# A change to a kernel

A Trainium2 kernel in raw Bass. Each change is traced through the code before it is run; then its result is given, and at the end why.

## The inputs

From the reference program:

~~~python
D_MODEL = 2048
BATCH = 1
SEQ = 256
DEPTH = 1
HEAD_DIM = 128
N_HEADS_FOX = 8
N_HEADS_MOBA = 8
WIDTH_FOX = N_HEADS_FOX * HEAD_DIM
WIDTH_MOBA = N_HEADS_MOBA * HEAD_DIM
FOX_Q_BLOCK = 128
MOBA_BLOCK = 256
MOBA_TOPK = 3
MOBA_Q_CHUNK = 16
D_FF = -(-(8 * D_MODEL) // (3 * 256)) * 256
ROPE_THETA = 10000.0
RMS_EPS = 1e-6
IN_COLS = 3 * WIDTH_FOX + 3 * WIDTH_MOBA + N_HEADS_FOX + 2 * D_MODEL
kernel_name = "hybrid_fox_moba_gated_swiglu"
_drawn_inputs = setup_inputs
def setup_inputs(seed: int = 0) -> dict:
    key = jax.random.key(seed)
    ks = jax.random.split(key, 12)
    f32 = jnp.float32
    def nrm(k, shape, fan_in):
        return jax.random.normal(k, shape, f32) * (fan_in ** -0.5)
    x = jax.random.normal(ks[0], (BATCH, SEQ, D_MODEL), f32)
    norm_mix = 1.0 + 0.02 * jax.random.normal(ks[1], (DEPTH, D_MODEL), f32)
    w_in = nrm(ks[2], (DEPTH, D_MODEL, IN_COLS), D_MODEL)
    b_forget = (jnp.linspace(1.0, 5.0, N_HEADS_FOX, dtype=f32)[None, :]
                + 0.1 * jax.random.normal(ks[3], (DEPTH, N_HEADS_FOX), f32))
    w_o_fox = nrm(ks[4], (DEPTH, WIDTH_FOX, D_MODEL), WIDTH_FOX)
    w_o_moba = nrm(ks[5], (DEPTH, WIDTH_MOBA, D_MODEL), WIDTH_MOBA)
    w_out = nrm(ks[6], (DEPTH, D_MODEL, D_MODEL), D_MODEL)
    norm_ffn = 1.0 + 0.02 * jax.random.normal(ks[7], (DEPTH, D_MODEL), f32)
    w_gate_up = nrm(ks[8], (DEPTH, D_MODEL, 2 * D_FF), D_MODEL)
    w_down = nrm(ks[9], (DEPTH, D_FF, D_MODEL), D_FF)
    norm_final = 1.0 + 0.02 * jax.random.normal(ks[10], (D_MODEL,), f32)
    return {"x": x, "norm_mix": norm_mix, "w_in": w_in, "b_forget": b_forget,
            "w_o_fox": w_o_fox, "w_o_moba": w_o_moba, "w_out": w_out,
            "norm_ffn": norm_ffn, "w_gate_up": w_gate_up, "w_down": w_down,
            "norm_final": norm_final}
def setup_inputs(seed=0):
    import zlib
    import numpy as np
    out = dict(_drawn_inputs(seed))
    spreads = {}
    factors = {'norm_mix': 7.118, 'norm_ffn': 3.903, 'norm_final': 2.864}
    for name, (base, spread) in spreads.items():
        noise = np.random.default_rng([zlib.crc32(name.encode()), seed]).standard_normal(out[name].shape)
        drawn = base * np.exp(spread * noise) if base else spread * noise
        out[name] = __import__('jax').numpy.asarray(drawn.astype(out[name].dtype))
    for name, factor in factors.items():
        out[name] = (out[name] * factor).astype(out[name].dtype)
    return out
~~~

## The kernel

This version passes the check below. Parts that the changes do not touch are left out, as marked.

~~~python
from contextlib import ExitStack
import concourse.bass as bass
from concourse import mybir
F32 = mybir.dt.float32
F32R = mybir.dt.float32r
ALU = mybir.AluOpType
ACT = mybir.ActivationFunctionType
AX = mybir.AxisListType
P = 128
TOKENS = 256
TT = TOKENS // P
D = 2048
HEAD = 128
HEADS = 8
WIDTH = HEADS * HEAD
D_FF = 5632
EPS = 1e-6
SCALE = float(HEAD) ** -0.5
MASKED = -1e30
COLS = 512
CHUNK_KT = 2
RING = 4
KT = D // P
FF_KT = D_FF // P
BLOCK_KT = COLS // P
IN_STEPS = KT // CHUNK_KT
O_STEPS = HEADS // CHUNK_KT
FF_STEPS = FF_KT // CHUNK_KT
GROUP_HEADS = COLS // HEAD
HALVES = HEADS // GROUP_HEADS
OUT_GROUPS = D // COLS
FF_GROUPS = D_FF // COLS
K_G, Q_G, V_G, GATE0_G, GATE1_G = range(5)
# ... lines 34 to 38 left out
C_FF = C_OUT + OUT_GROUPS * IN_STEPS
C_DOWN = C_FF + FF_GROUPS * 2 * IN_STEPS
CHUNKS = C_DOWN + OUT_GROUPS * FF_STEPS
PAIR_G = {K_G: (2, 1, 0), Q_G: (1, 2, 1), V_G: (0, 2, 1), GATE0_G: (1, 2, 2), GATE1_G: (0, 2, 2)}
PAIRS = (1, 0)
U_MERGE = 2 * PASSES + 1
# ... lines 45 to 50 stand in the diff
        self.number = i * per + base
        self.slot = base % RING
        self.use = i * (per // RING) + base // RING
        self.early = isinstance(self.number, int) and self.number < RING
def columns(i, start=0):
    return bass.ds(i * COLS + start, COLS)
def build(nc, x, norm_mix, w_in, b_forget, w_o_fox, w_o_moba, w_out, norm_ffn, w_gate_up, w_down,
          norm_final, rope_cos, rope_sin, out):
    x_rows = x.rearrange("b (t p) n -> p (b t) n", p=P)
    out_rows = out.rearrange("b (t p) n -> p (b t) n", p=P)
# ... lines 61 to 64 left out
    F_COL = 3 * WIDTH * 2
    GATE_COL = F_COL + HEADS
    with ExitStack() as ctx:
        sem = lambda name: ctx.enter_context(nc.semaphore(name))
        psum = lambda name, shape: ctx.enter_context(nc.psum_tensor(name, shape, F32))
        base = (nc.sbuf_base + 63) // 64 * 64
        at = [base]
        def place(name, shape, dtype=F32, offset=None):
            size = 4
            for n in shape[1:]:
                size *= n
            size = (size + 31) // 32 * 32
            if offset is None:
                offset = at[0]
                at[0] += size
            t = nc.alloc_sbuf_tensor_at(name, shape, dtype, offset=offset)
            return t, offset + size
        weight_raw, _ = place("weight_raw", [P, RING, CHUNK_KT, COLS])
        weight_high, _ = place("weight_high", [P, RING, CHUNK_KT, COLS], F32R)
        weight_low, _ = place("weight_low", [P, RING, CHUNK_KT, COLS], F32R)
        rows, _ = place("rows", [P, TT, D])
        second = at[0]
        o_high, _ = place("o_high", [P, 2 * HEADS, TOKENS], F32R)
        o_low, _ = place("o_low", [P, 2 * HEADS, TOKENS], F32R)
        x2_high, end = place("x2_high", [P, KT, TOKENS], F32R, offset=second)
        x2_low, end = place("x2_low", [P, KT, TOKENS], F32R, offset=end)
        scaled_rows, end = place("scaled_rows", [P, TT, D], offset=second)
        first = at[0]
        x_high, _ = place("x_high", [P, KT, TOKENS], F32R)
        x_low, _ = place("x_low", [P, KT, TOKENS], F32R)
        y_high, end = place("y_high", [P, KT, TOKENS], F32R, offset=first)
        y_low, end = place("y_low", [P, KT, TOKENS], F32R, offset=end)
        gates, _ = place("gates", [P, 2, TT, D])
        k_rows, _ = place("k_rows", [P, TT, COLS])
        q_rows, _ = place("q_rows", [P, TT, COLS])
        v_high, _ = place("v_high", [P, TT, COLS], F32R)
        v_low, _ = place("v_low", [P, TT, COLS], F32R)
        rope_a, _ = place("rope_a", [P, TT, COLS])
        rope_b, _ = place("rope_b", [P, TT, COLS])
        qk_high, _ = place("qk_high", [P, 2, TOKENS], F32R)
        qk_low, _ = place("qk_low", [P, 2, TOKENS], F32R)
        logits, _ = place("logits", [P, 3 * P])
        probs, _ = place("probs", [P, 3 * P])
        p_high, _ = place("p_high", [P, 3 * P], F32R)
        p_low, _ = place("p_low", [P, 3 * P], F32R)
        h_high, end = place("h_high", [P, FF_KT, TOKENS], F32R, offset=first)
        h_low, end = place("h_low", [P, FF_KT, TOKENS], F32R, offset=end)
        merge_a, end = place("merge_a", [P, TT, COLS], offset=end)
        merge_b, end = place("merge_b", [P, TT, COLS], offset=end)
        at[0] = max(at[0], end)
        identity, _ = place("identity", [P, P])
        causal, _ = place("causal", [P, 3 * P])
        up_to, _ = place("up_to", [P, 2 * P], F32R)
        gain_rows, _ = place("gain_rows", [KT, 2, P])
        gains, _ = place("gains", [P, 2, KT])
        w_forget, _ = place("w_forget", [P, KT, HEADS])
        w_forget_high, _ = place("w_forget_high", [P, KT, HEADS], F32R)
        w_forget_low, _ = place("w_forget_low", [P, KT, HEADS], F32R)
# ... lines 123 to 137 stand in the diff
        row_sum, _ = place("row_sum", [P, TT])
        row_sum_inv, _ = place("row_sum_inv", [P, TT])
        ones, _ = place("ones", [P, 2 * P])
        merge = (merge_a, merge_b)
        merge_y, silu, hidden_rows = k_rows, merge_a, merge_b
        final_gain, _ = place("final_gain", [P, D], offset=second + 4 * TT * D)
        acc = [psum(f"acc{n}", [P, TT, COLS]) for n in range(2)]
        turn2 = psum("turn2", [P, 2, COLS])
# ... lines 146 to 152 stand in the diff
        x_landed = [sem(f"x_landed{n}") for n in range(OUT_GROUPS)]
        stored = sem("stored")
        raw_landed = [sem(f"raw_landed{n}") for n in range(RING)]
        raw_free = sem("raw_free")
        high_ready = sem("high_ready")
        chunk_used = sem("chunk_used")
        evacuated = [sem(f"evacuated{n}") for n in range(3)]
        zeroed, consts = sem("zeroed"), sem("consts")
# ... lines 161 to 167 stand in the diff
        forget_vec, forget_act = sem("forget_vec"), sem("forget_act")
        decay_rounded, decay_split = sem("decay_rounded"), sem("decay_split")
        decay_summed, decay_ready = sem("decay_summed"), sem("decay_ready")
        rope_vec = sem("rope_vec")
        qk_in_psum, qk_rounded, qk_split = sem("qk_in_psum"), sem("qk_rounded"), sem("qk_split")
        v_rounded = sem("v_rounded")
        scores_in_psum, scores_masked = sem("scores_in_psum"), sem("scores_masked")
        row_max_ready, exp_done = sem("row_max_ready"), sem("exp_done")
        row_sum_inverted, probs_ready = sem("row_sum_inverted"), sem("probs_ready")
        p_in_psum, p_rounded, p_split = sem("p_in_psum"), sem("p_rounded"), sem("p_split")
        o_in_psum, o_rounded, o_split = sem("o_in_psum"), sem("o_rounded"), sem("o_split")
# ... lines 179 to 185 stand in the diff
        def pair_use(g, it):
            pair, per, n = PAIR_G[g]
            return pair, it * per + n
        block = ctx.enter_context(nc.Block())
        @block.sync
        def _(sp):
            for b in range(OUT_GROUPS):
                piece = slice(b * COLS, (b + 1) * COLS)
# ... lines 194 to 216 left out
            with sp.Fori(1, FF_GROUPS + 1) as n_1:
                for c in range(2 * IN_STEPS):
                    load(Chunk(n_1 - 1, 2 * IN_STEPS, C_FF + c),
                         w_ff_c[c % IN_STEPS][:, :, columns(n_1, D_FF * (c // IN_STEPS) - COLS)])
            with sp.Fori(1, OUT_GROUPS // 2 + 1) as i_1:
# ... lines 222 to 235 stand in the diff
            pool.wait_ge(zeroed, 3)
            pool.affine_select(out=identity[:, :], in_=identity[:, :], compare_op=ALU.not_equal, fill=1.0,
                               base=0, pattern=[[-1, P]], channel_multiplier=1).then_inc(consts, 1)
            for n in (0, 2):
                own = causal[:, n * P:(n + 1) * P]
                pool.affine_select(out=own, in_=own, compare_op=ALU.is_ge, fill=MASKED,
# ... lines 242 to 252 stand in the diff
            act.dma_start(bias_forget[:, :], b_forget.broadcast_to([P, HEADS])).then_inc(small_landed, 16)
# ... lines 254 to 261 stand in the diff
                    act.wait_ge(chunk_used, chunk.number - RING + 1)
                act.activation(weight_high[:, chunk.slot, :, :], weight_raw[:, chunk.slot, :, :], ACT.Copy)\
                   .then_inc(high_ready, 1)
            def round_block(dst, kt, scales, number):
                act.wait_ge(block_turned, number + 1)
                if scales is None:
                    act.activation(dst[:, bass.ds(kt, BLOCK_KT), :],
                                   turn[:, :, :].rearrange("p a (j n) -> p (a j) n", n=TOKENS), ACT.Copy)\
                       .then_inc(block_rounded, 1)
                    return
                for j in range(BLOCK_KT):
# ... lines 273 to 303 stand in the diff
            act.activation(forget[:, 4, :, :], forget[:, 3, :, :], ACT.Ln, bias=1.0).then_inc(forget_act, 1)
            act.wait_ge(rstd_ready, 1)
            def take_out(dst, g, it, half, branch, scales):
                pair, use = pair_use(g, it)
                act.wait_ge(chunk_used, Chunk(half, HALF_STEPS, HALVES * branch * HALF_STEPS
                                              + (g + 1) * IN_STEPS - 1).number + 1)
                for t in range(TT):
                    last = act.activation(dst[:, t, :], acc[pair][:, t, :], ACT.Copy, scale=scales[:, t:t + 1])
                last.then_inc(v_rounded if g == V_G else evacuated[pair], 1)
            def take_out_gate(g, it, half, branch):
                pair, _ = pair_use(g, it)
                act.wait_ge(chunk_used, Chunk(half, HALF_STEPS, HALVES * branch * HALF_STEPS
                                              + (g + 1) * IN_STEPS - 1).number + 1)
                for t in range(TT):
                    last = act.activation(gates[:, branch, t, bass.ds(half * 2 * COLS + COLS * (g - GATE0_G), COLS)],
                                          acc[pair][:, t, :], ACT.Copy, scale=rstd[:, 0, t:t + 1])
                last.then_inc(evacuated[pair], 1)
            for branch in range(2):
                with act.Fori(0, HALVES) as half:
                    it = half + HALVES * branch
                    for s in range(HALF_STEPS):
                        if branch == 0 and s == IN_STEPS - 1:
# ... lines 326 to 335 stand in the diff
                            if at_step == VALUES:
                                act.wait_ge(o_in_psum, head + 1)
                                act.activation(o_high[:, bass.ds(head, 1), :],
                                               ps_o[:, 0:TOKENS].unsqueeze(1), ACT.Copy).then_inc(o_rounded, 1)
# ... lines 340 to 343 left out
                            if at_step == SCORES:
# ... lines 345 to 347 left out
                                act.activation(probs[:, P:3 * P], logits[:, P:3 * P], ACT.Exp,
                                               bias=row_max_neg[:, 1:2], accum_out=row_sum[:, 1:2])\
                                   .then_inc(exp_done, 1)
# ... lines 351 to 356 stand in the diff
            def merge_steps(n, first):
                for s in range(2 * O_STEPS):
# ... lines 359 to 364 left out
                    if s == 2 and not first:
                        round_block(y_high, (n - 1) * BLOCK_KT, None, n + B_MERGE - 1)
                    round_chunk(Chunk(n, 2 * O_STEPS, C_MERGE + s + RING))
# ... lines 368 to 383 stand in the diff
                        if n == 0:
                            round_block(y_high, (OUT_GROUPS - 1) * BLOCK_KT, None, B_OUT - 1)
# ... lines 386 to 392 stand in the diff
                    if s == 0 and first:
                        root(1)
# ... lines 395 to 399 left out
                    if s == IN_STEPS - 1:
                        if first:
                            act.wait_ge(rstd_ready, 2)
                        act.wait_ge(chunk_used, Chunk(n, 2 * IN_STEPS, C_FF + s).number + 1)
                        for t in range(TT):
                            last = act.activation(silu[:, t, :], acc[PAIRS[0]][:, t, :], ACT.Silu,
                                                  scale=rstd[:, 1, t:t + 1])
                        last.then_inc(evacuated[PAIRS[0]], 1)
                    round_chunk(Chunk(n, 2 * IN_STEPS, C_FF + s + RING))
# ... lines 409 to 430 stand in the diff
                dve.wait_ge(high_ready, chunk.number + 1)
                dve.tensor_tensor(weight_low[:, chunk.slot, :, :], weight_raw[:, chunk.slot, :, :],
                                  weight_high[:, chunk.slot, :, :].bitcast(F32), ALU.subtract)\
                   .then_inc(raw_free, 1)
            def rest_of_block(high, low, kt, scales, number):
                dve.wait_ge(block_rounded, number + 1)
                if scales is None:
                    dve.tensor_tensor(low[:, bass.ds(kt, BLOCK_KT), :],
                                      turn[:, :, :].rearrange("p a (j n) -> p (a j) n", n=TOKENS),
                                      high[:, bass.ds(kt, BLOCK_KT), :].bitcast(F32), ALU.subtract)\
                       .then_inc(block_split, 1)
                    return
                for j in range(BLOCK_KT):
                    last = dve.scalar_tensor_tensor(
                        out=low[:, kt + j, :], in0=turn[:, j // 2, (j % 2) * TOKENS:(j % 2 + 1) * TOKENS],
# ... lines 446 to 456 stand in the diff
                dve.wait_ge(norm_act, n + 1)
                dve.reciprocal(y0, root_v).then_inc(norm_vec, 1)
                dve.wait_ge(norm_vec, 4 * n + 2)
                dve.tensor_tensor(t1, y0, y0, ALU.mult).then_inc(norm_vec, 1)
                dve.wait_ge(norm_vec, 4 * n + 3)
# ... lines 462 to 491 stand in the diff
                dve.scalar_tensor_tensor(out=forget[:, 0, t, :], in0=ps_forget[:, t, :], scalar=rstd[:, 0, t:t + 1],
                                         in1=bias_forget[:, :], op0=ALU.mult, op1=ALU.add)\
                   .then_inc((forget_vec, evacuated[0])[t], 1)
            dve.wait_ge(forget_vec, 1)
            dve.wait_ge(evacuated[0], 1)
            dve.tensor_scalar(forget[:, 2, :, :], forget[:, 0, :, :], -1.0, None, ALU.mult).then_inc(forget_vec, 1)
# ... lines 498 to 503 stand in the diff
                                     in1=forget[:, 4, :, :].rearrange("p t h -> p (t h)"),
                                     op0=ALU.max, op1=ALU.add).then_inc(forget_vec, 1)
            for kq in range(2):
                for t in range(TT):
                    for cs in range(2):
                        scale = rstd[:, 0, t:t + 1] if kq == 0 else rstd_q[:, t:t + 1]
# ... lines 510 to 513 left out
            def rotate(dst, g, it, half, branch, kq, turn_no):
                pair, use = pair_use(g, it)
# ... lines 516 to 522 left out
                done = half * 6 + 8 + 3 * turn_no
# ... lines 524 to 528 left out
            for branch in range(2):
                with dve.Fori(0, HALVES) as half:
                    it = half + HALVES * branch
                    for s in range(HALF_STEPS):
# ... lines 533 to 538 left out
                        if branch == 0 and s == IN_STEPS + 1:
                            dve.wait_ge(decay_summed, it + 1)
# ... lines 541 to 543 left out
                            dve.wait_ge(decay_ready, it + 1)
                        if branch == 1 and s == IN_STEPS - 1:
# ... lines 546 to 559 stand in the diff
                            if at_step == VALUES:
                                dve.wait_ge(o_rounded, head + 1)
# ... lines 562 to 588 left out
                            if at_step == SCORES + 1:
                                dve.wait_ge(exp_done, head + 1)
                                dve.reciprocal(row_sum_inv[:, :], row_sum[:, :]).then_inc(row_sum_inverted, 1)
                                dve.wait_ge(row_sum_inverted, head + 1)
# ... lines 593 to 598 stand in the diff
                    if s == 2 and not first:
                        rest_of_block(y_high, y_low, (n - 1) * BLOCK_KT, None, n + B_MERGE - 1)
                    for branch, dst in enumerate(merge):
                        if s == (branch + 1) * O_STEPS - 1:
                            pair = PAIRS[branch]
                            dve.wait_ge(chunk_used, Chunk(n, 2 * O_STEPS, C_MERGE + s).number + 1)
# ... lines 605 to 607 left out
                    if s == 2 * O_STEPS - 1:
                        for pair in PAIRS:
                            dve.wait_ge(evacuated[pair], n + U_MERGE + 1)
                        dve.tensor_tensor(merge_y[:, :, :], merge[0][:, :, :], merge[1][:, :, :], ALU.add)\
                           .then_inc(merged, 1)
                    rest_of_chunk(Chunk(n, 2 * O_STEPS, C_MERGE + s + RING))
# ... lines 614 to 628 stand in the diff
                        if n == 0:
                            rest_of_block(y_high, y_low, (OUT_GROUPS - 1) * BLOCK_KT, None, B_OUT - 1)
# ... lines 631 to 635 left out
            def ff_steps(n, first):
                for s in range(2 * IN_STEPS):
# ... lines 638 to 644 left out
                    if s == 2 * IN_STEPS - 1:
# ... lines 646 to 651 left out
                        last.then_inc(evacuated[PAIRS[1]], 1)
                    rest_of_chunk(Chunk(n, 2 * IN_STEPS, C_FF + s + RING))
# ... lines 654 to 665 stand in the diff
                                          rows[:, :, n * COLS:(n + 1) * COLS], gain, ALU.mult)\
# ... lines 667 to 683 stand in the diff
                        o = acc[pair][:, t, :]
# ... lines 685 to 715 stand in the diff
                pe.wait_ge(evacuated[2], it + 1)
                n = GROUP_HEADS
# ... lines 718 to 825 left out
            def ff_steps(n, first):
                for s in range(2 * IN_STEPS):
                    which, c = divmod(s, IN_STEPS)
# ... lines 829 to 839 left out
                    if c == 0:
                        pe.wait_ge(evacuated[pair], n + U_FF)
                    if s == IN_STEPS - BLOCK_KT // CHUNK_KT and first:
                        pe.wait_ge(block_split, B_FF)
                    multiply(Chunk(n, 2 * IN_STEPS, C_FF + s), x2_high, x2_low, c * CHUNK_KT, pair,
                             c == 0, c == IN_STEPS - 1)
# ... lines 846 to 864 stand in the diff
    import numpy as np
    import concourse.bacc as bacc
    from concourse.bass_utils import run_bass_kernel_spmd
    half = HEAD // 2
# ... lines 869 to 879 left out
~~~

## The check

Each version is built for the chip and then run in the instruction-level simulator with its race detector on. The run must end, and the outputs must be finite and agree with the reference within bounds. A version can fail by a data race, a semaphore race, a deadlock, NaN or inf, wrong values, a read of memory that it has not written, or a refusal by the build. The simulator fills memory that was never written with NaN and refuses most reads of bytes that still belong to an earlier tile.

## Change 1, to the kernel above

~~~diff
--- before.py
+++ after.py
@@ -45,6 +45,7 @@
 U_OUT = U_MERGE + OUT_GROUPS
 U_FF = U_OUT + OUT_GROUPS // 2
 U_DOWN = U_FF + FF_GROUPS
+ACT_RESULT, DVE_RESULT = (0, 3 * D // 8), ((3 * D // 8, 5 * D // 8), (5 * D // 8, D))
 B_MERGE, B_OUT, B_FF = 0, OUT_GROUPS, 2 * OUT_GROUPS
 class Chunk:
     def __init__(self, i, per, base):
@@ -123,15 +124,16 @@
         bias_forget, _ = place("bias_forget", [P, HEADS])
         rope, _ = place("rope", [P, 2, TT, HEAD // 2])
         rope_kq, _ = place("rope_kq", [P, 2, 2, TT, HEAD // 2])
+        forget_turned, _ = place("forget_turned", [HEADS, TOKENS])
         forget, _ = place("forget", [P, 5, TT, HEADS])
         decay_rows, _ = place("decay_rows", [P, TT, HEADS])
         decay_high, _ = place("decay_high", [P, TT, GROUP_HEADS], F32R)
         decay_low, _ = place("decay_low", [P, TT, GROUP_HEADS], F32R)
         decay_sum, _ = place("decay_sum", [P, TT, GROUP_HEADS])
-        squares, _ = place("squares", [P, 3, TT, OUT_GROUPS])
-        mean_square, _ = place("mean_square", [P, 3, TT])
-        norm_tmp, _ = place("norm_tmp", [P, 3, 6, TT])
-        rstd, _ = place("rstd", [P, 3, TT])
+        squares, _ = place("squares", [P, 4, TT, OUT_GROUPS])
+        mean_square, _ = place("mean_square", [P, 4, TT])
+        norm_tmp, _ = place("norm_tmp", [P, 4, 6, TT])
+        rstd, _ = place("rstd", [P, 4, TT])
         eps, _ = place("eps", [P, 1])
         rstd_q, _ = place("rstd_q", [P, TT])
         row_max_neg, _ = place("row_max_neg", [P, TT])
@@ -146,7 +148,8 @@
         acc.append(turn2)
         turn = psum("turn", [P, 2, COLS])
         ps_qk, ps_scores, ps_probs, ps_o = turn[:, 0, :], turn[:, 1, :], turn2[:, 0, :], turn2[:, 1, :]
-        ps_forget = acc[0][:, 0, 0:TT * HEADS].rearrange("p (t h) -> p t h", t=TT)
+        ps_forget_turned = acc[0][0:HEADS, 0, 0:TOKENS]
+        ps_forget = acc[0][:, 1, 0:TT * HEADS].rearrange("p (t h) -> p t h", t=TT)
         ps_gain = acc[1][:, 1, 0:2 * KT].rearrange("p (g k) -> p g k", g=2)
         small_landed, wf_landed, gain_landed, fin_landed = map(
             sem, ("small_landed", "wf_landed", "gain_landed", "fin_landed"))
@@ -161,7 +164,9 @@
         gains_turned = sem("gains_turned")
         x_turned, x_rounded, x_split = sem("x_turned"), sem("x_rounded"), sem("x_split")
         wf_rounded, wf_split = sem("wf_rounded"), sem("wf_split")
-        forget_logits = sem("forget_logits")
+        forget_multiplied, forget_taken, forget_logits = map(
+            sem, ("forget_multiplied", "forget_taken", "forget_logits"))
+        eps_ready = sem("eps_ready")
         squares_ready = sem("squares_ready")
         norm_vec, norm_act = sem("norm_vec"), sem("norm_act")
         squares_summed, rstd_ready, rstd_q_ready = sem("squares_summed"), sem("rstd_ready"), sem("rstd_q_ready")
@@ -179,7 +184,7 @@
         gate_ready = sem("gate_ready")
         merged = sem("merged")
         block_turned, block_rounded, block_split = sem("block_turned"), sem("block_rounded"), sem("block_split")
-        rows_added, final_scaled = sem("rows_added"), sem("final_scaled")
+        tile_done, rows_added, final_scaled = sem("tile_done"), sem("rows_added"), sem("final_scaled")
         result_act, result_dve = sem("result_act"), sem("result_dve")
         def split_count(chunk):
             return chunk.number + RING + 1
@@ -222,14 +227,15 @@
                 for c in range(2 * FF_STEPS):
                     load(Chunk(i_1 - 1, 2 * FF_STEPS, C_DOWN + c),
                          w_down_c[c % FF_STEPS][:, :, bass.ds(i_1 * (2 * COLS) + COLS * (c // FF_STEPS - 2), COLS)])
-            for ready, count, (t, part) in ((result_dve, 1, (1, 0)), (result_act, 1, (0, 0)),
-                                            (result_dve, 2, (1, 1)), (result_dve, 3, (0, 1))):
-                cols = slice(part * D // 2, (part + 1) * D // 2)
-                sp.wait_ge(ready, count)
-                sp.dma_start(out_rows[:, t, cols], scaled_rows[:, t, cols]).then_inc(stored, 16)
-            sp.wait_ge(stored, 16 * 2 * TT)
+            for t in range(TT):
+                for ready, count, (a, b) in ((result_dve, 2 * t + 1, DVE_RESULT[0]), (result_act, t + 1, ACT_RESULT),
+                                             (result_dve, 2 * t + 2, DVE_RESULT[1])):
+                    sp.wait_ge(ready, count)
+                    sp.dma_start(out_rows[:, t, a:b], scaled_rows[:, t, a:b]).then_inc(stored, 16)
+            sp.wait_ge(stored, 16 * 3 * TT)
         @block.gpsimd
         def _(pool):
+            pool.memset(eps[:, :], EPS).then_inc(eps_ready, 1)
             pool.memset(identity[:, :], 0.0).then_inc(zeroed, 1)
             pool.memset(causal[:, :], 0.0).then_inc(zeroed, 1)
             pool.memset(ones[:, 0:2 * P], 1.0).then_inc(zeroed, 1)
@@ -242,11 +248,12 @@
                                    base=0, pattern=[[-1, P]], channel_multiplier=1).then_inc(consts, 1)
             pool.affine_select(out=ones[:, 0:P], in_=ones[:, 0:P], compare_op=ALU.is_ge, fill=0.0,
                                base=0, pattern=[[1, P]], channel_multiplier=-1).then_inc(consts, 1)
-            pool.memset(eps[:, :], EPS).then_inc(consts, 1)
-            pool.wait_ge(consts, 5)
+            pool.wait_ge(consts, 4)
             pool.tensor_copy(up_to[:, :], ones[:, 0:2 * P]).then_inc(consts, 1)
         @block.scalar
         def _(act):
+            act.dma_start(w_forget[:, :, :], w_in.rearrange("l (k p) n -> p (l k) n", p=P)[:, :, F_COL:GATE_COL])\
+               .then_inc(wf_landed, 16)
             for n, g in enumerate((norm_mix, norm_ffn)):
                 act.dma_start(gain_rows[:, n, :], g.rearrange("l (k p) -> (l k) p", p=P))\
                    .then_inc(gain_landed, 16)
@@ -254,8 +261,6 @@
             for n, table in enumerate((rope_cos, rope_sin)):
                 act.dma_start(rope[:, n, :, :], table.rearrange("(t p) d -> p t d", p=P))\
                    .then_inc(small_landed, 16)
-            act.dma_start(w_forget[:, :, :], w_in.rearrange("l (k p) n -> p (l k) n", p=P)[:, :, F_COL:GATE_COL])\
-               .then_inc(wf_landed, 16)
             def round_chunk(chunk):
                 act.wait_ge(raw_landed[chunk.slot], chunk.use * 16 + 16)
                 if not chunk.early:
@@ -273,31 +278,44 @@
                     last = act.activation(dst[:, kt + j, :], turn[:, j // 2, (j % 2) * TOKENS:(j % 2 + 1) * TOKENS],
                                           ACT.Copy, scale=scales[:, kt + j:kt + j + 1])
                 last.then_inc(block_rounded, 1)
-            def root(n):
+            def root(n, t=slice(0, TT)):
                 act.wait_ge(squares_summed, n + 1)
-                act.activation(norm_tmp[:, n, 0, :], norm_tmp[:, n, 5, :], ACT.Sqrt, scale=1.0 / D,
+                act.activation(norm_tmp[:, n, 0, t], norm_tmp[:, n, 5, t], ACT.Sqrt, scale=1.0 / D,
                                bias=eps[:, 0:1]).then_inc(norm_act, 1)
             def load_root_table():
                 act.activation(norm_tmp[:, 0, 4, 0:1], eps[:, 0:1], ACT.Sqrt)
-            act.wait_ge(consts, 6)
+            def square_piece(b):
+                act.wait_ge(x_landed[b], 16)
+                for t in range(TT):
+                    piece = slice(b * COLS, (b + 1) * COLS)
+                    last = act.activation(gates[:, 0, t, piece], rows[:, t, piece], ACT.Square,
+                                          accum_out=squares[:, 0, t, b:b + 1])
+                if b == OUT_GROUPS - 1:
+                    last.then_inc(squares_ready, 1)
+            act.wait_ge(eps_ready, 1)
             load_root_table()
+            act.wait_ge(wf_landed, 16)
+            act.activation(w_forget_high[:, :, :], w_forget[:, :, :], ACT.Copy).then_inc(wf_rounded, 1)
+            square_piece(0)
             act.wait_ge(evacuated[1], 1)
             for b in range(KT // BLOCK_KT):
                 act.wait_ge(x_turned, b + 1)
                 pair = (turn, turn2)[b % 2]
                 for j in range(BLOCK_KT):
                     kt = b * BLOCK_KT + j
-                    last = act.activation(x_high[:, kt, :], pair[:, j // 2, (j % 2) * TOKENS:(j % 2 + 1) * TOKENS],
-                                          ACT.Copy, scale=gains[:, 0, kt:kt + 1])
-                last.then_inc(x_rounded, 1)
-            act.wait_ge(wf_landed, 16)
-            act.activation(w_forget_high[:, :, :], w_forget[:, :, :], ACT.Copy).then_inc(wf_rounded, 1)
-            for c in range(RING):
-                round_chunk(Chunk(0, RING, c))
-            for t in range(TT):
-                last = act.activation(gates[:, 0, t, :], rows[:, t, :], ACT.Square, accum_out=squares[:, 0, t, 0:1])
-            last.then_inc(squares_ready, 1)
+                    act.activation(x_high[:, kt, :], pair[:, j // 2, (j % 2) * TOKENS:(j % 2 + 1) * TOKENS],
+                                   ACT.Copy, scale=gains[:, 0, kt:kt + 1]).then_inc(x_rounded, 1)
+                if b == 1:
+                    square_piece(1)
+            round_chunk(Chunk(0, RING, 0))
+            act.wait_ge(forget_multiplied, 1)
+            act.activation(forget_turned[:, :], ps_forget_turned, ACT.Copy).then_inc(forget_taken, 1)
+            round_chunk(Chunk(0, RING, 1))
+            square_piece(2)
+            square_piece(3)
             root(0)
+            round_chunk(Chunk(0, RING, 2))
+            round_chunk(Chunk(0, RING, 3))
             act.wait_ge(forget_vec, 3)
             act.activation(forget[:, 3, :, :], forget[:, 1, :, :], ACT.Exp, scale=-1.0).then_inc(forget_act, 1)
             act.wait_ge(forget_act, 1)
@@ -326,10 +344,6 @@
                             take_out(k_rows, K_G, it, half, branch, rstd[:, 0, :])
                         if branch == 0 and s == 2 * IN_STEPS - 1:
                             take_out(q_rows, Q_G, it, half, branch, rstd_q)
-                        if s == 3 * IN_STEPS - 1:
-                            take_out(v_high, V_G, it, half, branch, rstd[:, 0, :])
-                        if s == 4 * IN_STEPS - 1:
-                            take_out_gate(GATE0_G, it, half, branch)
                         for h in range(GROUP_HEADS):
                             head = it * GROUP_HEADS + h
                             at_step = s - HEAD_STEPS * h
@@ -351,6 +365,10 @@
                             if at_step == TURN_P:
                                 act.wait_ge(p_in_psum, head + 1)
                                 act.activation(p_high[:, :], ps_probs[:, 0:3 * P], ACT.Copy).then_inc(p_rounded, 1)
+                        if s == 3 * IN_STEPS - 1:
+                            take_out(v_high, V_G, it, half, branch, rstd[:, 0, :])
+                        if s == 4 * IN_STEPS - 1:
+                            take_out_gate(GATE0_G, it, half, branch)
                         if s == HALF_STEPS - 1:
                             take_out_gate(GATE1_G, it, half, branch)
                         round_chunk(Chunk(half, HALF_STEPS, HALVES * branch * HALF_STEPS + s + RING))
@@ -368,16 +386,9 @@
             merge_steps(0, True)
             with act.Fori(1, OUT_GROUPS) as n:
                 merge_steps(n, False)
-            def sum_squares(norm, n, use, by_tile=False):
-                for t in range(TT):
-                    if by_tile and t == 0:
-                        act.wait_ge(rows_added, 1)
-                    else:
-                        act.wait_ge(evacuated[PAIRS[n % 2]], use + n // 2 + 1)
-                    last = act.activation(merge_a[:, t, :], rows[:, t, n * COLS:(n + 1) * COLS], ACT.Square,
-                                          accum_out=squares[:, norm, t, n:n + 1])
-                if n == OUT_GROUPS - 1:
-                    last.then_inc(squares_ready, 1)
+            def sum_squares(sums, t, n):
+                return act.activation(merge_a[:, t, :], rows[:, t, n * COLS:(n + 1) * COLS], ACT.Square,
+                                      accum_out=sums[:, t, n:n + 1])
             for n in range(OUT_GROUPS):
                 for s in range(IN_STEPS):
                     if s == 2:
@@ -386,7 +397,11 @@
                         else:
                             round_block(x2_high, (n - 1) * BLOCK_KT, gains[:, 1, :], B_OUT + n - 1)
                     if s == IN_STEPS - 1:
-                        sum_squares(1, n, U_OUT)
+                        act.wait_ge(evacuated[PAIRS[n % 2]], U_OUT + n // 2 + 1)
+                        for t in range(TT):
+                            last = sum_squares(squares[:, 1, :, :], t, n)
+                        if n == OUT_GROUPS - 1:
+                            last.then_inc(squares_ready, 1)
                     round_chunk(Chunk(n, IN_STEPS, C_OUT + s + RING))
             def ff_steps(n, first):
                 for s in range(2 * IN_STEPS):
@@ -409,22 +424,28 @@
             ff_steps(0, True)
             with act.Fori(1, FF_GROUPS) as n:
                 ff_steps(n, False)
-            round_block(h_high, (FF_GROUPS - 1) * BLOCK_KT, None, B_FF + FF_GROUPS - 1)
             act.wait_ge(chunk_used, C_DOWN)
             act.dma_start(final_gain[:, :], norm_final.rearrange("(a n) -> a n", a=1).broadcast_to([P, D]))\
                .then_inc(fin_landed, 16)
             load_root_table()
             for n in range(OUT_GROUPS):
                 for s in range(FF_STEPS):
-                    if s == FF_STEPS - 1:
-                        sum_squares(2, n, U_DOWN, by_tile=n == OUT_GROUPS - 1)
+                    if n == 0 and s == 2:
+                        round_block(h_high, (FF_GROUPS - 1) * BLOCK_KT, None, B_FF + FF_GROUPS - 1)
+                    if s == FF_STEPS - 1 and n < OUT_GROUPS - 1:
+                        act.wait_ge(evacuated[PAIRS[n % 2]], U_DOWN + n // 2 + 1)
+                        for t in range(TT):
+                            sum_squares(squares[:, 2 + t, :, :], t, n)
                     if C_DOWN + n * FF_STEPS + s + RING < CHUNKS:
                         round_chunk(Chunk(0, RING, C_DOWN + n * FF_STEPS + s + RING))
-            root(2)
-            act.wait_ge(rstd_ready, 3)
-            act.wait_ge(final_scaled, OUT_GROUPS)
-            act.activation(scaled_rows[:, 0, 0:D // 2], scaled_rows[:, 0, 0:D // 2], ACT.Copy,
-                           scale=rstd[:, 2, 0:1]).then_inc(result_act, 1)
+            for t in range(TT):
+                act.wait_ge(rows_added, t + 1)
+                sum_squares(squares[:, 2 + t, :, :], t, OUT_GROUPS - 1).then_inc(squares_ready, 1)
+                root(2 + t, slice(t, t + 1))
+                act.wait_ge(rstd_ready, 3 + t)
+                act.wait_ge(final_scaled, OUT_GROUPS + t)
+                piece = scaled_rows[:, t, slice(*ACT_RESULT)]
+                act.activation(piece, piece, ACT.Copy, scale=rstd[:, 2 + t, t:t + 1]).then_inc(result_act, 1)
         @block.vector
         def _(dve):
             def rest_of_chunk(chunk):
@@ -446,11 +467,11 @@
                         scalar=scales[:, kt + j:kt + j + 1], in1=high[:, kt + j, :].bitcast(F32),
                         op0=ALU.mult, op1=ALU.subtract)
                 last.then_inc(block_split, 1)
-            def root(n):
-                v, root_v, total = mean_square[:, n, :], norm_tmp[:, n, 0, :], norm_tmp[:, n, 5, :]
-                y0, t1, t2 = (norm_tmp[:, n, 1 + k, :] for k in range(3))
+            def root(n, t=slice(0, TT)):
+                v, root_v, total = mean_square[:, n, t], norm_tmp[:, n, 0, t], norm_tmp[:, n, 5, t]
+                y0, t1, t2 = (norm_tmp[:, n, 1 + k, t] for k in range(3))
                 dve.wait_ge(squares_ready, n + 1)
-                dve.tensor_reduce(total, squares[:, n, :, 0:OUT_GROUPS if n else 1], AX.X, ALU.add)\
+                dve.tensor_reduce(total, squares[:, n, t, :], AX.X, ALU.add)\
                    .then_inc(squares_summed, 1)
                 dve.wait_ge(squares_summed, n + 1)
                 dve.tensor_scalar(v, total, 1.0 / D, EPS, ALU.mult, ALU.add).then_inc(norm_vec, 1)
@@ -462,30 +483,29 @@
                 dve.scalar_tensor_tensor(out=t2, in0=v, scalar=-0.5, in1=t1, op0=ALU.mult, op1=ALU.mult)\
                    .then_inc(norm_vec, 1)
                 dve.wait_ge(norm_vec, 4 * n + 4)
-                dve.scalar_tensor_tensor(out=rstd[:, n, :], in0=t2, scalar=1.5, in1=y0, op0=ALU.add, op1=ALU.mult)\
+                dve.scalar_tensor_tensor(out=rstd[:, n, t], in0=t2, scalar=1.5, in1=y0, op0=ALU.add, op1=ALU.mult)\
                    .then_inc(rstd_ready, 1)
                 dve.wait_ge(rstd_ready, n + 1)
             dve.wait_ge(gains_turned, 1)
             dve.tensor_copy(gains[:, :, :], ps_gain).then_inc(evacuated[1], 1)
             dve.wait_ge(evacuated[1], 1)
-            for b in range(KT // BLOCK_KT):
-                dve.wait_ge(x_rounded, b + 1)
-                pair = (turn, turn2)[b % 2]
-                for j in range(BLOCK_KT):
-                    kt = b * BLOCK_KT + j
-                    last = dve.scalar_tensor_tensor(
-                        out=x_low[:, kt, :], in0=pair[:, j // 2, (j % 2) * TOKENS:(j % 2 + 1) * TOKENS],
-                        scalar=gains[:, 0, kt:kt + 1], in1=x_high[:, kt, :].bitcast(F32),
-                        op0=ALU.mult, op1=ALU.subtract)
-                last.then_inc(x_split, 1)
             dve.wait_ge(wf_rounded, 1)
             dve.tensor_tensor(w_forget_low[:, :, :], w_forget[:, :, :], w_forget_high[:, :, :].bitcast(F32),
                               ALU.subtract).then_inc(wf_split, 1)
-            for c in range(RING):
-                rest_of_chunk(Chunk(0, RING, c))
+            for kt in range(KT):
+                b, j = divmod(kt, BLOCK_KT)
+                if kt % 2 == 0:
+                    dve.wait_ge(x_rounded, kt + 2)
+                dve.scalar_tensor_tensor(
+                    out=x_low[:, kt, :], in0=(turn, turn2)[b % 2][:, j // 2, (j % 2) * TOKENS:(j % 2 + 1) * TOKENS],
+                    scalar=gains[:, 0, kt:kt + 1], in1=x_high[:, kt, :].bitcast(F32),
+                    op0=ALU.mult, op1=ALU.subtract).then_inc(x_split, 1)
+            rest_of_chunk(Chunk(0, RING, 0))
+            rest_of_chunk(Chunk(0, RING, 1))
             root(0)
             dve.tensor_scalar(rstd_q[:, :], rstd[:, 0, :], SCALE, None, ALU.mult).then_inc(rstd_q_ready, 1)
             dve.wait_ge(rstd_q_ready, 1)
+            rest_of_chunk(Chunk(0, RING, 2))
             dve.wait_ge(forget_logits, 1)
             dve.wait_ge(small_landed, 48)
             for t in range(TT):
@@ -498,6 +518,7 @@
             dve.wait_ge(forget_vec, 2)
             dve.tensor_tensor(forget[:, 1, :, :], forget[:, 0, :, :], forget[:, 2, :, :], ALU.max)\
                .then_inc(forget_vec, 1)
+            rest_of_chunk(Chunk(0, RING, 3))
             dve.wait_ge(forget_act, 2)
             dve.scalar_tensor_tensor(out=decay_rows[:, :, :].rearrange("p t h -> p (t h)"),
                                      in0=forget[:, 2, :, :].rearrange("p t h -> p (t h)"), scalar=0.0,
@@ -546,14 +567,6 @@
                             rotate(k_rows, K_G, it, half, branch, 0, 0)
                         if branch == 1 and s == 2 * IN_STEPS - 1:
                             rotate(q_rows, Q_G, it, half, branch, 1, 1)
-                        if s == 3 * IN_STEPS - 1:
-                            pair, _ = pair_use(V_G, it)
-                            dve.wait_ge(v_rounded, it + 1)
-                            for t in range(TT):
-                                last = dve.scalar_tensor_tensor(
-                                    out=v_low[:, t, :], in0=acc[pair][:, t, :], scalar=rstd[:, 0, t:t + 1],
-                                    in1=v_high[:, t, :].bitcast(F32), op0=ALU.mult, op1=ALU.subtract)
-                            last.then_inc(evacuated[pair], 1)
                         for h in range(GROUP_HEADS):
                             head = it * GROUP_HEADS + h
                             at_step = s - HEAD_STEPS * h
@@ -593,6 +606,14 @@
                                 dve.tensor_scalar(probs[:, 0:P], probs[:, 0:P], row_sum_inv[:, 0:1], None, ALU.mult)
                                 dve.tensor_scalar(probs[:, P:3 * P], probs[:, P:3 * P], row_sum_inv[:, 1:2], None,
                                                   ALU.mult).then_inc(probs_ready, 1)
+                        if s == 3 * IN_STEPS - 1:
+                            pair, _ = pair_use(V_G, it)
+                            dve.wait_ge(v_rounded, it + 1)
+                            for t in range(TT):
+                                last = dve.scalar_tensor_tensor(
+                                    out=v_low[:, t, :], in0=acc[pair][:, t, :], scalar=rstd[:, 0, t:t + 1],
+                                    in1=v_high[:, t, :].bitcast(F32), op0=ALU.mult, op1=ALU.subtract)
+                            last.then_inc(evacuated[pair], 1)
                         rest_of_chunk(Chunk(half, HALF_STEPS, HALVES * branch * HALF_STEPS + s + RING))
             def merge_steps(n, first):
                 for s in range(2 * O_STEPS):
@@ -614,15 +635,10 @@
             merge_steps(0, True)
             with dve.Fori(1, OUT_GROUPS) as n:
                 merge_steps(n, False)
-            def add_residual(n, last_chunk, by_tile=False):
+            def add_residual(n, last_chunk):
                 pair, piece = acc[PAIRS[n % 2]], rows[:, :, n * COLS:(n + 1) * COLS]
                 dve.wait_ge(chunk_used, last_chunk + 1)
-                if by_tile:
-                    dve.tensor_tensor(piece[:, 0, :], pair[:, 0, :], piece[:, 0, :], ALU.add).then_inc(rows_added, 1)
-                    dve.tensor_tensor(piece[:, 1, :], pair[:, 1, :], piece[:, 1, :], ALU.add)\
-                       .then_inc(evacuated[PAIRS[n % 2]], 1)
-                else:
-                    dve.tensor_tensor(piece, pair[:, :, :], piece, ALU.add).then_inc(evacuated[PAIRS[n % 2]], 1)
+                dve.tensor_tensor(piece, pair[:, :, :], piece, ALU.add).then_inc(evacuated[PAIRS[n % 2]], 1)
             for n in range(OUT_GROUPS):
                 for s in range(IN_STEPS):
                     if s == 2:
@@ -654,12 +670,13 @@
             ff_steps(0, True)
             with dve.Fori(1, FF_GROUPS) as n:
                 ff_steps(n, False)
-            rest_of_block(h_high, h_low, (FF_GROUPS - 1) * BLOCK_KT, None, B_FF + FF_GROUPS - 1)
-            dve.wait_ge(fin_landed, 16)
             for n in range(OUT_GROUPS):
                 for s in range(FF_STEPS):
-                    if s == FF_STEPS - 1:
-                        add_residual(n, C_DOWN + (n + 1) * FF_STEPS - 1, by_tile=n == OUT_GROUPS - 1)
+                    if n == 0 and s == 2:
+                        rest_of_block(h_high, h_low, (FF_GROUPS - 1) * BLOCK_KT, None, B_FF + FF_GROUPS - 1)
+                        dve.wait_ge(fin_landed, 16)
+                    if s == FF_STEPS - 1 and n < OUT_GROUPS - 1:
+                        add_residual(n, C_DOWN + (n + 1) * FF_STEPS - 1)
                         dve.wait_ge(evacuated[PAIRS[n % 2]], U_DOWN + n // 2 + 1)
                         gain = final_gain[:, n * COLS:(n + 1) * COLS].unsqueeze(1).broadcast_to([P, TT, COLS])
                         dve.tensor_tensor(scaled_rows[:, :, n * COLS:(n + 1) * COLS],
@@ -667,17 +684,28 @@
                            .then_inc(final_scaled, 1)
                     if C_DOWN + n * FF_STEPS + s + RING < CHUNKS:
                         rest_of_chunk(Chunk(0, RING, C_DOWN + n * FF_STEPS + s + RING))
-            root(2)
-            dve.wait_ge(final_scaled, OUT_GROUPS)
-            for t, part in ((1, 0), (1, 1), (0, 1)):
-                piece = scaled_rows[:, t, part * D // 2:(part + 1) * D // 2]
-                dve.tensor_scalar(piece, piece, rstd[:, 2, t:t + 1], None, ALU.mult).then_inc(result_dve, 1)
+            cols = slice(D - COLS, D)
+            for t in range(TT):
+                if t == 0:
+                    dve.wait_ge(tile_done, 1)
+                else:
+                    dve.wait_ge(chunk_used, CHUNKS)
+                dve.tensor_tensor(rows[:, t, cols], acc[PAIRS[(OUT_GROUPS - 1) % 2]][:, t, :], rows[:, t, cols],
+                                  ALU.add).then_inc(rows_added, 1)
+                dve.wait_ge(rows_added, t + 1)
+                dve.tensor_tensor(scaled_rows[:, t, cols], rows[:, t, cols], final_gain[:, cols], ALU.mult)\
+                   .then_inc(final_scaled, 1)
+                root(2 + t, slice(t, t + 1))
+                dve.wait_ge(final_scaled, OUT_GROUPS + t)
+                for a, b in DVE_RESULT:
+                    piece = scaled_rows[:, t, a:b]
+                    dve.tensor_scalar(piece, piece, rstd[:, 2 + t, t:t + 1], None, ALU.mult).then_inc(result_dve, 1)
         @block.tensor
         def _(pe):
-            def multiply(chunk, high, low, kt, pair, first, last):
+            def multiply(chunk, high, low, kt, pair, first, last, tiles=range(TT), done=chunk_used):
                 pe.wait_ge(raw_free, split_count(chunk))
                 for k in range(CHUNK_KT):
-                    for t in range(TT):
+                    for t in tiles:
                         x_h = high[:, kt + k, t * P:(t + 1) * P]
                         x_l = low[:, kt + k, t * P:(t + 1) * P]
                         w_h, w_l = weight_high[:, chunk.slot, k, :], weight_low[:, chunk.slot, k, :]
@@ -685,31 +713,42 @@
                         pe.matmul(o, x_h, w_h, start=first and k == 0, stop=False)
                         pe.matmul(o, x_h, w_l, start=False, stop=False)
                         mm = pe.matmul(o, x_l, w_h, start=False, stop=last and k == CHUNK_KT - 1)
-                mm.then_inc(chunk_used, 1)
+                if done is not None:
+                    mm.then_inc(done, 1)
             def turn_block(src, pair, what=block_turned):
                 for j in range(BLOCK_KT):
                     for t in range(TT):
                         last = pe.transpose(pair[:, j // 2, (j % 2) * TOKENS + t * P:(j % 2) * TOKENS + (t + 1) * P],
                                             src[:, t, j * P:(j + 1) * P], identity[:, :])
                 last.then_inc(what, 1)
-            pe.wait_ge(consts, 6)
+            pe.wait_ge(consts, 5)
             pe.wait_ge(gain_landed, 32)
             for n in range(2):
                 last = pe.transpose(ps_gain[:, n, :], gain_rows[:, n, :], identity[0:KT, 0:KT])
             last.then_inc(gains_turned, 1)
+            def forget_block(b):
+                pe.wait_ge(x_split, (b + 1) * BLOCK_KT)
+                for kt in range(b * BLOCK_KT, (b + 1) * BLOCK_KT):
+                    for n, (w, xt) in enumerate(((w_forget_high, x_high), (w_forget_low, x_high),
+                                                 (w_forget_high, x_low))):
+                        last = pe.matmul(ps_forget_turned, w[:, kt, :], xt[:, kt, :], start=kt == 0 and n == 0,
+                                         stop=kt == KT - 1 and n == 2)
+                if b == KT // BLOCK_KT - 1:
+                    last.then_inc(forget_multiplied, 1)
             for b in range(KT // BLOCK_KT):
                 pe.wait_ge(x_landed[b], 16)
                 if b >= 2:
-                    pe.wait_ge(x_split, b - 1)
+                    pe.wait_ge(x_split, (b - 1) * BLOCK_KT)
                 turn_block(rows[:, :, b * COLS:(b + 1) * COLS], (turn, turn2)[b % 2], x_turned)
-            pe.wait_ge(x_split, KT // BLOCK_KT)
-            pe.wait_ge(wf_split, 1)
+                if b == 1:
+                    pe.wait_ge(wf_split, 1)
+                if b >= 1:
+                    forget_block(b - 1)
+            forget_block(KT // BLOCK_KT - 1)
+            pe.wait_ge(forget_taken, 1)
             for t in range(TT):
-                for kt in range(KT):
-                    x_h, x_l = x_high[:, kt, t * P:(t + 1) * P], x_low[:, kt, t * P:(t + 1) * P]
-                    pe.matmul(ps_forget[:, t, :], x_h, w_forget_high[:, kt, :], start=kt == 0, stop=False)
-                    pe.matmul(ps_forget[:, t, :], x_h, w_forget_low[:, kt, :], start=False, stop=False)
-                    last = pe.matmul(ps_forget[:, t, :], x_l, w_forget_high[:, kt, :], start=False, stop=kt == KT - 1)
+                last = pe.transpose(ps_forget[:, t, :], forget_turned[:, t * P:(t + 1) * P],
+                                    identity[0:HEADS, 0:HEADS])
             last.then_inc(forget_logits, 1)
             def sum_decay(it):
                 pe.wait_ge(decay_split, it + 1)
@@ -846,19 +885,23 @@
             ff_steps(0, True)
             with pe.Fori(1, FF_GROUPS) as n:
                 ff_steps(n, False)
-            pe.wait_ge(evacuated[PAIRS[1]], U_DOWN)
-            pe.wait_ge(block_split, B_FF + FF_GROUPS - 1)
-            turn_block(hidden_rows, turn)
-            with pe.Fori(0, OUT_GROUPS // 2) as i:
-                for s in range(2 * FF_STEPS):
-                    which, c = divmod(s, FF_STEPS)
-                    pair = PAIRS[which]
+            for n in range(OUT_GROUPS):
+                pair, chunk = PAIRS[n % 2], lambda c: Chunk(0, RING, C_DOWN + n * FF_STEPS + c)
+                whole = FF_STEPS - (RING if n == OUT_GROUPS - 1 else 0)
+                for c in range(whole):
+                    if n == 0 and c == 2:
+                        pe.wait_ge(evacuated[PAIRS[1]], U_DOWN)
+                        pe.wait_ge(block_split, B_FF + FF_GROUPS - 1)
+                        turn_block(hidden_rows, turn)
                     if c == 0:
-                        pe.wait_ge(evacuated[pair], i + U_DOWN)
-                    if s == FF_STEPS - BLOCK_KT // CHUNK_KT:
+                        pe.wait_ge(evacuated[pair], n // 2 + U_DOWN)
+                    if c == FF_STEPS - BLOCK_KT // CHUNK_KT:
                         pe.wait_ge(block_split, B_FF + FF_GROUPS)
-                    multiply(Chunk(i, 2 * FF_STEPS, C_DOWN + s), h_high, h_low, c * CHUNK_KT, pair,
-                             c == 0, c == FF_STEPS - 1)
+                    multiply(chunk(c), h_high, h_low, c * CHUNK_KT, pair, c == 0, c == FF_STEPS - 1)
+            for t in range(TT):
+                for c in range(whole, FF_STEPS):
+                    multiply(chunk(c), h_high, h_low, c * CHUNK_KT, pair, False, c == FF_STEPS - 1, (t,),
+                             chunk_used if t == TT - 1 else tile_done if c == FF_STEPS - 1 else None)
 _INS = ["x", "norm_mix", "w_in", "b_forget", "w_o_fox", "w_o_moba", "w_out", "norm_ffn", "w_gate_up", "w_down",
         "norm_final"]
 def kernel(**inputs):
~~~

### Trace

1. Hunks in order.
- Constants: ACT_RESULT = (0, 768), DVE_RESULT = (768, 1280), (1280, 2048).
- New `forget_turned` [8, 256]; `squares`, `mean_square`, `norm_tmp`, `rstd` get a fourth row.
- `ps_forget_turned` in acc[0] bank 0, partitions 0..7; `ps_forget` moves to acc[0] bank 1.
- New semaphores `forget_multiplied`, `forget_taken`, `eps_ready`, `tile_done`.
- SP: six stores, `stored` to 96.
- Pool: `eps` memset first; `consts` ends at 5.
- ACT prologue: w_forget DMA first, squares in four pieces, `x_rounded` per kt, forget copy.
- ACT and DVE: V and gate0 evacuation move behind the head loop.
- ACT, DVE, PE down phase: last hidden block at n=0, s=2; last group by tile.
- PE: forget matmul with swapped operands, then two transposes.

2. Constants. Pool increments `consts` for identity, two causal selects and ones: 4, met by `pool.wait_ge(consts, 4)`. The `up_to` copy makes 5, which PE awaits. ACT reads `eps` after `eps_ready`. Counts agree.

3. x split. ACT writes x_high[kt] and raises `x_rounded` to kt+1. DVE waits kt+2 at even kt: 2, 4, ..., 16. Can DVE read a bank ACT still reads? A bank holds j = 0,1 or j = 2,3, so the wait for kt+2 covers both ACT reads of it; ACT is then on the other bank. PE refills `turn` at b=2 after `x_split` >= 4 and `turn2` at b=3 after >= 8, which covers all DVE reads, and through `x_rounded` the ACT reads. `gains` is read by ACT after `evacuated[1]` >= 1. No conflict.

4. Prologue deadlock? DVE waits `wf_rounded`, which ACT gives before any wait on DVE. PE at b=1 waits `wf_split`, given before the x_low loop. `forget_block(0)` needs `x_split` 4, which needs `x_turned` 1 only. ACT's `round_chunk(1)` follows `forget_multiplied`, which needs `x_split` 16; DVE gives that before `rest_of_chunk(0)`. ACT `root(0)` needs `squares_summed` 1; DVE reaches it after chunks 0 and 1, both rounded earlier. ACT rounds chunk 3 before `forget_vec` 3, and DVE gives 3 before `rest_of_chunk(3)`. No cycle.

5. Squares. Each piece waits its `x_landed[b]`; `squares[:, 0, t, 0..3]` are all written before the increment on piece 3, t=1. Earlier columns are covered by ACT's strict FIFO queue (the Trainium skill, PSUM page, states it), with the increment on the last instruction. The reduce reads four written columns.

6. Forget path. The matmul has stationary [128, 8] float32r, moving [128, 256], output [8, 256] fp32, 1 KiB within one bank. Does an interleaved transpose clear its written-bits? The transposes go to `turn` and `turn2`, other banks; only kt=0, n=0 has start. Whether an 8-column float32r stationary operand is refused, the Trainium skill does not say beyond recording an M=70 case with float32r. ACT copies after `forget_multiplied`; PE transposes [8, 128] to [128, 8] with an 8×8 identity after `forget_taken`. DVE reads bank 1 after `forget_logits`. ACT's read of bank 0 precedes `evacuated[0]` through `forget_taken` and `forget_logits`. Closed.

7. Moved V evacuation at s=23. It now follows the head work of the same step on both engines. PE would hang only if that step's head work needed `evacuated` of V first. The PE head loop and HEAD_STEPS are left out; this cannot be traced.

8. Down phase, n=0. PE c=0 uses pair PAIRS[0] = 1 and waits `evacuated[1]` >= U_DOWN, given by ACT's Silu. Chunks 0 and 1 read h kt 0..3, split long before. At c=2 PE waits `evacuated[0]` >= U_DOWN and `block_split` >= 18, then turns `hidden_rows`. ACT `round_block` number 18 waits `block_turned` 19 at s=2, after rounding chunks C_DOWN+4, +5; those need `chunk_used` >= C_DOWN+1, +2, which PE gives at c=0, 1. PE waits `block_split` 19 at c=20, before kt 40..43. `act.wait_ge(chunk_used, C_DOWN)` still guards the `final_gain` DMA over x2_low. Closed.

9. Last group. CHUNKS = C_DOWN+88; whole = 18. PE gives increments for c=0..17, reaching CHUNKS-4. The last rounded chunk, CHUNKS-1, needs `chunk_used` >= CHUNKS-4: met. Tile 0 runs c=18..21 and raises `tile_done` at c=21; tile 1 raises `chunk_used` four times to CHUNKS. Slots are not refilled afterwards. DVE reads acc[0] bank 0 while PE writes bank 1. Counts: `rows_added` 1, 2; `final_scaled` 3 plus 1 = 4, 5; `squares_ready` 3, 4; `norm_vec` four per root; `rstd_ready` 3, 4. `result_dve` 1..4, `result_act` 1..2; the three ranges cover 0..2048. `squares[:, 2+t, t, 0..3]` are all written.

10. Dummy outputs in `merge_a`. At n=0..2 `sum_squares` writes `merge_a[:, t, :]` with no increment, each n behind a wait on `evacuated`; the tail writes it again. Is the write-after-write ordered? By the waits: each `sum_squares` is followed by a `round_chunk`, whose `high_ready` DVE awaits before it gives the next `evacuated` or `rows_added`, and ACT awaits that before it writes `merge_a` again. The old code had the same unsignalled writes for n < 3, and the bytes are never read.

11. Tail semaphores on DVE. `result_dve` gets 1, 2 at t=0 and 3, 4 at t=1, each from DVE in queue order; SP waits 1, 2, 3, 4. Single producer each. `final_scaled` 4 and 5 come from DVE alone. ACT waits `final_scaled` >= 4 at t=0; increment 5 needs `chunk_used` and follows in DVE order. ACT's piece, columns 0..768, was scaled at n=0, 1, covered by that wait. DVE's in-place multiply follows its own wait on `final_scaled`. `root(3)` uses separate rows of `norm_tmp`.

12. `load_root_table` writes `norm_tmp[:, 0, 4, 0:1]`, unread. `mean_square` slices with `slice(t, t+1)` give [128, 1]; the reduce maps [128, 1, 4] to [128, 1]. Legal shapes. ACT's Square of `rows[:, t, cols]` follows `rows_added`; DVE only reads those bytes afterwards.

13. acc[0] reuse at n=3: PE waits `evacuated[0]` >= U_DOWN+1, given by `add_residual(1)`. The K group's first write to acc in the attention loop rests on left-out lines. SBUF growth is about 1.2 KiB per partition; the total is not formed here.

14. Weighing. No printed line shows a missing wait, a miscount or an unwritten read. The riskiest new access is DVE's read of acc[0] tile 0 while PE still accumulates tile 1; `dve.wait_ge(tile_done, 1)` and the separate banks close it. Open points are the 8-column float32r stationary operand, space, and the untraced head loop. The forecast is a pass.

Verdict before the run: it passes the check (chance of passing: 66 in 100).

### Result

The version passed the check.

## Why change 1 passed

A near version failed with a data race:

~~~text
PsumBankConflict: PSUM bank conflict (core 0): DVE READ(turn) and the earlier Activation READ(turn) both use PSUM bank 6, partitions 0-31, and nothing orders them: the earlier instruction is Activation instruction #12 and engine DVE is only synchronized with Activation instructions through #11.
Prior Instruction I-1479 : ACT Activation out=[dt.float32r@x_high_58_set+256:[[4096, 128], [1, 256]]] in=[dt.float32@turn_set+256:[[1024, 128], [1, 256]], 0, dt.float32@gains_83_set+1:[[32, 128], [1, 1]], 0] func=ActivationFunctionType.Copy  update:S[x_rounded]++1
[cut]
~~~

From that version to this one:

~~~diff
--- before.py
+++ after.py
@@ -495,5 +495,6 @@
             for kt in range(KT):
                 b, j = divmod(kt, BLOCK_KT)
-                dve.wait_ge(x_rounded, kt + 1)
+                if kt % 2 == 0:
+                    dve.wait_ge(x_rounded, kt + 2)
                 dve.scalar_tensor_tensor(
                     out=x_low[:, kt, :], in0=(turn, turn2)[b % 2][:, j // 2, (j % 2) * TOKENS:(j % 2 + 1) * TOKENS],
~~~

The tightest place is the finer handoff of the x split: `x_rounded` now counts per kt, so VectorE can start on a block while ScalarE still copies out of it. Each bank of `turn` holds two slices of 256 columns, j = 0,1 or j = 2,3. The rule, from the Trainium skill's PSUM page and from the message alike: two engines must be kept apart per bank and quadrant, reads against reads and disjoint columns included.

The near version had `dve.wait_ge(x_rounded, kt + 1)`. At kt = 0 VectorE reads columns 0..255 once `x_rounded` is 1, while ScalarE's kt = 1 copy may read columns 256..511 of the same bank. The message shows that copy: `turn_set+256`, `x_high_58_set+256`, `gains_83_set+1`, Activation #12, with DVE synchronized only through #11. The DVE instruction is cut; it is likely the kt = 0 `scalar_tensor_tensor`.

Here `if kt % 2 == 0: dve.wait_ge(x_rounded, kt + 2)` waits for 2, 4, ..., 16, so both ScalarE reads of a bank are complete first and ScalarE has moved to another bank. The kernel before the change was protected by one increment per block of four. On the chip that page reports an error and wrong reads for such a pair; not run here.

The trace in hindsight. Step 3 decided it. One false count, step 13: "SBUF growth is about 1.2 KiB per partition"; recounted it is 1024 + 32 + 32 = 1088 bytes, since `mean_square` and `rstd` stay at 32 after rounding. Steps 7 and 13 rested on left-out lines; steps 8 and 9 took `U_DOWN` and `C_DOWN` from partly printed code. Step 10 leaned in part on the old code. The pass settles, for the build and simulator only, the 8-column float32r stationary operand, the space and the moved V evacuation; none of these was run on a chip.

To carry over. When a semaphore between two engines that read one PSUM tensor is made finer, map each slice to its 2 KiB bank and check that the consumer's wait covers every access of the other engine to that bank, reads of disjoint columns included.
